# A change to a kernel

A Trainium2 kernel in raw Bass. Each change is traced through the code before it is run; then its result is given, and at the end why.

## The inputs

From the reference program:

~~~python
D_MODEL = 1024
BATCH = 1
SEQ = 512
DEPTH = 2
N_MIXERS = 3
D_FF = 2816
LN_EPS = 1e-5
ALPHA = (2 * DEPTH) ** 0.25
BETA = (8 * DEPTH) ** -0.25
GRID_W = 64
NA_HEADS = 16
NA_HEAD_DIM = D_MODEL // NA_HEADS
NA_ROWS = 8
NA_COLS = 16
NA_QB = 16
HGRN_HEAD_DIM = 128
HGRN_HEADS = D_MODEL // HGRN_HEAD_DIM
HGRN_CHUNK = 64
S5_GROUP_CH = 16
S5_STATE = 64
S5_GROUPS = D_MODEL // S5_GROUP_CH
S5_GROUP_BLOCK = 16
N_NA_LAYERS = (DEPTH + N_MIXERS - 1) // N_MIXERS
N_HGRN_LAYERS = (DEPTH + N_MIXERS - 2) // N_MIXERS
N_S5_LAYERS = (DEPTH + N_MIXERS - 3) // N_MIXERS
kernel_name = 'hybrid_na_hgrn2_s5_macaron_deepnorm_encoder'
_drawn_inputs = setup_inputs
def setup_inputs(seed: int = 0) -> dict:
    key = jax.random.key(seed)
    ks = jax.random.split(key, 24)
    d = D_MODEL
    def nrm(k, shape, s):
        return jax.random.normal(k, shape, jnp.float32) * s
    s5_shape = (N_S5_LAYERS, 2, S5_GROUPS, S5_STATE)
    n_idx = jnp.arange(S5_STATE, dtype=jnp.float32)
    return {
        'x': nrm(ks[0], (BATCH, SEQ, d), 1.0),
        'c': nrm(ks[1], (BATCH, d), 1.0),
        'ada_w': nrm(ks[2], (DEPTH, d, 9 * d), d ** -0.5),
        'ada_b': nrm(ks[3], (DEPTH, 9 * d), 0.01),
        'ln_g': 1.0 + nrm(ks[4], (DEPTH, 3, d), 0.01),
        'ln_b': nrm(ks[5], (DEPTH, 3, d), 0.01),
        'ffn_w_in': nrm(ks[6], (DEPTH, 2, d, 2 * D_FF), d ** -0.5),
        'ffn_w_out': nrm(ks[7], (DEPTH, 2, D_FF, d), BETA * D_FF ** -0.5),
        'na_w_qkv': nrm(ks[8], (N_NA_LAYERS, d, 3 * d), d ** -0.5),
        'na_rpb': nrm(ks[9], (N_NA_LAYERS, NA_HEADS, 2 * NA_ROWS - 1, 2 * NA_COLS - 1), 0.1),
        'na_w_out': nrm(ks[10], (N_NA_LAYERS, d, d), BETA * d ** -0.5),
        'hgrn_w_in': nrm(ks[11], (N_HGRN_LAYERS, d, 5 * d), d ** -0.5),
        'hgrn_lb_logits': nrm(ks[12], (2, DEPTH, d), 0.1),
        'hgrn_norm_g': 1.0 + nrm(ks[13], (N_HGRN_LAYERS, d), 0.01),
        'hgrn_w_out': nrm(ks[14], (N_HGRN_LAYERS, d, d), BETA * d ** -0.5),
        's5_a_re': -0.5 + nrm(ks[15], s5_shape, 0.01),
        's5_a_im': math.pi * n_idx + nrm(ks[16], s5_shape, 0.01),
        's5_log_dt': jax.random.uniform(ks[17], (N_S5_LAYERS, 2, S5_GROUPS), jnp.float32, math.log(1e-3), math.log(1e-1)),
        's5_b_re': nrm(ks[18], (N_S5_LAYERS, S5_GROUPS, S5_STATE, S5_GROUP_CH), (2 * S5_GROUP_CH) ** -0.5),
        's5_b_im': nrm(ks[19], (N_S5_LAYERS, S5_GROUPS, S5_STATE, S5_GROUP_CH), (2 * S5_GROUP_CH) ** -0.5),
        's5_c_re': nrm(ks[20], (N_S5_LAYERS, S5_GROUPS, S5_GROUP_CH, S5_STATE), S5_STATE ** -0.5),
        's5_c_im': nrm(ks[21], (N_S5_LAYERS, S5_GROUPS, S5_GROUP_CH, S5_STATE), S5_STATE ** -0.5),
        's5_d': nrm(ks[22], (N_S5_LAYERS, d), 1.0),
        's5_w_out': nrm(ks[23], (N_S5_LAYERS, d, 2 * d), BETA * d ** -0.5),
    }
def setup_inputs(seed=0):
    import zlib
    import numpy as np
    out = dict(_drawn_inputs(seed))
    spreads = {}
    factors = {'ada_b': 7.337, 'na_rpb': 8.0, 'hgrn_lb_logits': 8.0, 'hgrn_norm_g': 8.0}
    for name, (base, spread) in spreads.items():
        noise = np.random.default_rng([zlib.crc32(name.encode()), seed]).standard_normal(out[name].shape)
        drawn = base * np.exp(spread * noise) if base else spread * noise
        out[name] = jnp.asarray(drawn.astype(out[name].dtype))
    for name, factor in factors.items():
        out[name] = (out[name] * factor).astype(out[name].dtype)
    return out
~~~

## The kernel

This version passes the check below. Parts that the changes do not touch are left out, as marked.

~~~python
from contextlib import ExitStack
import concourse.bass as bass
from concourse import mybir
class Phase:
    def __init__(self, kind, iters, body, kt, ffn=None, layer=None, sub=None, half=None, tile0=0, mixer=None, last=False,
                 per_tile=1, ln=None):
        self.kind, self.iters, self.body, self.kt = kind, iters, body, kt
        self.ffn, self.layer, self.sub, self.half, self.tile0 = ffn, layer, sub, half, tile0
        self.mixer, self.last, self.per_tile, self.ln = mixer, last, per_tile, ln
        self.ada = None
class AdaRide:
    def __init__(self, n, ride0, layer, half0, start=0):
        self.n, self.ride0, self.layer, self.half0, self.start = n, ride0, layer, half0, start
P = 128
# ... lines 15 to 22 left out
T = 512
D = 1024
KT = D // P
F = 2816
FT = F // P
LAYERS = 2
# ... lines 29 to 38 left out
KEYS = ROWS * KW
# ... lines 40 to 47 left out
HG_BANK = [0, 1, 2, 0, 1]
MIX_OUT_BANK = [[0, 1, 2, 4], [5, 0, 1, 2]]
CH = 64
NCH = T // CH
HALF_PAIRS = [12, 10]
NLN = 6
PIPELINED = ("na", "hg")
DVE_CENTRED = 4
FIN_ACT = [2, 5, 7]
FIN_DVE = [0, 1, 3, 4, 6]
FIN_LAST = 7
FIN_BANK = [0, 1, 2, 3, 5, 6, 7, 4]
# ... lines 60 to 65 stand in the diff
BOOT_K0 = [0, 4, 6, 8]
BOOT_DVE = [8, 7, 7]
BOOT_BASE = [0, 7, 13]
BOOT_Q = 3
BOOT_STEPS = 19
X_BANK = [4, 5, 3]
class Semaphores:
    def __init__(self, sem):
        self.w_hi_done = sem("w_hi_done")
        self.w_lo_done = sem("w_lo_done")
        self.unit_done = sem("unit_done")
        self.pair_free = sem("pair_free")
        self.silu_done = sem("silu_done")
        self.g32_done = sem("g32_done")
# ... lines 80 to 85 stand in the diff
        self.zeroed = sem("zeroed")
        self.stat_done = sem("stat_done")
        self.mean_taken = sem("mean_taken")
        self.mean_spread = sem("mean_spread")
        self.mean_copied = sem("mean_copied")
        self.tok_done = sem("tok_done")
        self.var_done = sem("var_done")
        self.sd_done = sem("sd_done")
        self.rstd_spread = sem("rstd_spread")
        self.rstd_done = sem("rstd_done")
        self.cent_done = sem("cent_done")
        self.pool_cent_done = sem("pool_cent_done")
        self.norm_done = sem("norm_done")
        self.h_hi_done = sem("h_hi_done")
# ... lines 100 to 191 left out
def plan_phases():
    phases = []
    def add(**k):
# ... lines 195 to 215 left out
    for n, ph in enumerate(phases):
        ph.n = n
        ph.u0, ph.p0, ph.y0, ph.t0 = unit, pair, otile, stat
        ph.uses, ph.last_user = list(uses), list(last_user)
# ... lines 220 to 231 left out
def build(nc, x_in, c_in, ada_w, ada_b, ln_g, ln_b, ffn_w_in, ffn_w_out, na_w_qkv, na_rpb, na_w_out,
# ... lines 233 to 235 left out
    with ctx:
        def sb(name, shape, dt=F32, where=ctx):
            return where.enter_context(nc.sbuf_tensor(name, shape, dt))
        sb("lead", [P, 96])
        x = sb("x", [P, KT, T])
        h_hi = sb("h_hi", [P, KT, T], F32R)
        h_lo = sb("h_lo", [P, KT, T], F32R)
        raw = [sb(f"raw{s}", [P, KT, P]) for s in range(4)]
        w_hi = [sb(f"w_hi{s}", [P, KT, P], F32R) for s in range(4)]
        w_lo = [sb(f"w_lo{s}", [P, KT, P], F32R) for s in range(4)]
        zt = [sb(f"zt{i}", [P, T]) for i in range(2)]
        sq = sb("sq", [P, T])
# ... lines 248 to 250 left out
        tok = sb("tok", [P, 4, T // P])
        h32 = [sb(f"h32_{i}", [P, T]) for i in range(2)]
        ident = sb("ident", [P, P])
# ... lines 254 to 262 left out
        A = sb("A", [P, NLN, KT])
        B = sb("B", [P, NLN, KT])
# ... lines 265 to 290 left out
        with reg:
# ... lines 292 to 298 left out
            bias = [sb(f"bias{i}", [P, 3, KEYS], where=reg) for i in range(2)]
# ... lines 300 to 346 left out
        ps = ctx.enter_context(nc.psum_tensor("ps", [P, 8, 512], F32))
        flat = ps[:].rearrange("p b n -> p (b n)")
        S = Semaphores(lambda name: ctx.enter_context(nc.semaphore(name)))
# ... lines 350 to 380 left out
        def drive(eng, convert, finish, end, after, ride=None, tail=None, gather=None):
            for n, ph in enumerate(phases):
# ... lines 383 to 395 left out
                first = 1
                if ph.kind in PIPELINED:
                    steps(1)
                    steps(2)
                    first = 3
                if ph.ada is not None and ph.ada.start == 1:
                    steps(1)
                    first = 2
# ... lines 404 to 431 left out
        def _(sp):
            def load(ph, i, s):
                slot_free(sp, S.w_lo_done, ph, i, s)
                if ph.kind == "hg" and s == 4 and isinstance(i, int):
                    sp.wait_ge(S.unit_done, ph.u0)
# ... lines 437 to 453 left out
            def boot_load(q, row):
                k0, k1 = BOOT_K0[q], BOOT_K0[q + 1]
                src = ada[0, row, :, 0:2 * D].rearrange("p (m c) -> p m c", m=2)[:, :, k0 * P:k1 * P]
# ... lines 457 to 465 left out
                sp.dma_start(dst.rearrange("p (m c) -> p m c", m=2), src).then_inc(S.boot_loaded[b], 16)
# ... lines 467 to 494 left out
            for n, ph in enumerate(phases):
                if ph.kind == "na":
                    sp.wait_ge(S.tab_in, 16)
                    sp.wait_ge(S.unit_done, ph.u0)
                    tab_loads(0)
                if ph is phases[-1]:
                    sp.wait_ge(S.g_ready, phases[n - 1].p0 + 2 * phases[n - 1].iters)
                with sp.Fori(1, ph.iters) as i:
                    for s in range(ph.body):
                        load(ph, i, s)
                        if ph.ada is not None:
# ... lines 506 to 509 left out
                for s in range(4):
                    if nxt is not None and s < nxt.body:
                        load(nxt, 0, s)
                    if nxt is not None and nxt.ada is not None and nxt.ada.start == 0:
                        ada_loads(nxt, 0, s)
                if nxt is not None and nxt.body == 5:
                    load(nxt, 0, 4)
            for h in range(2):
                for dst, src in ((last_gain(h), ln_g), (last_shift(h), ln_b)):
                    row = src[LAYERS - 1, 2:3, h * HM:(h + 1) * HM]
                    sp.dma_start(dst, row.to_broadcast([P, HM])).then_inc(S.fin_in, 16)
# ... lines 521 to 525 left out
        def _(act):
            def convert(ph, i, s):
                act.wait_ge(S.w_loaded[s], lot(ph, i, s))
                slot_free(act, S.unit_done, ph, i, s)
                nc.scalar.activation(w_hi[s][:, 0:ph.kt, :], raw[s][:, 0:ph.kt, :], ACT.Copy).then_inc(S.w_hi_done, 1)
            def finish(ph, i, s):
                if ph.kind == "in" and s % 2 == 1:
                    pair = ph.p0 + s // 2 + i * 2
                    act.wait_ge(S.unit_done, unit_of(ph, i, s) + 1)
                    act.wait_ge(S.pair_free, pair + 1)
                    nc.scalar.activation(s_tmp[s // 2][:], ps[:, s - 1, :], ACT.Silu).then_inc(S.silu_done, 1)
# ... lines 537 to 545 stand in the diff
                    if s == 0:
                        act.wait_ge(S.unit_done, unit_of(ph, i, s) + 1)
                        if not (isinstance(i, int) and i == 0):
                            act.wait_ge(S.s_mm, i * 2)
                        nc.scalar.activation(q_sb[:, ::-1, ::-1].rearrange("p c r -> p r c"), ps[:, 0, :].rearrange("p (r c) -> p r c", r=ROWS),
                                             ACT.Copy, scale=HD ** -0.5).then_inc(S.q_ready, 1)
                        if not (isinstance(i, int) and i == 0):
                            keys_turned(i - 1)
# ... lines 554 to 568 left out
            def hgrn_step(ph, i, s):
                later = not (isinstance(i, int) and i == 0)
                bank = ps[:, HG_BANK[s], :]
                if s in (0, 1):
# ... lines 573 to 575 left out
                    nc.scalar.activation(f_sig[s][:], bank, ACT.Sigmoid).then_inc(S.ev_done, 1)
# ... lines 577 to 580 left out
                if s == 2:
# ... lines 582 to 585 left out
                    nc.scalar.activation(v_raw[:], bank, ACT.Copy).then_inc(S.ev_done, 1)
                    for d in range(2):
# ... lines 588 to 592 left out
                        nc.scalar.activation(lg[d][:], lg[d][:], ACT.Exp, scale=-1.0).then_inc(S.e2_done, 1)
                if s == 3:
# ... lines 595 to 599 left out
                    nc.scalar.activation(q_sig[:], bank, ACT.Sigmoid).then_inc(S.ev_done, 1)
# ... lines 601 to 604 left out
                if s == 4:
# ... lines 606 to 609 left out
                    nc.scalar.activation(gt_sig[:], bank, ACT.Sigmoid).then_inc(S.ev_done, 1)
# ... lines 611 to 631 left out
            def root(j, heads_gated):
# ... lines 633 to 636 left out
                nc.scalar.activation(hstat[:, 1], hstat[:, 0], ACT.Ln, bias=eps_col[:], scale=1.0 / P).then_inc(S.lnv_done, 1)
                act.wait_ge(S.lnv_done, j + 1)
                nc.scalar.activation(hstat[:, 1], hstat[:, 1], ACT.Exp, scale=-0.5).then_inc(S.hrstd_done, 1)
            def exponent(j, hp):
                act.wait_ge(S.neg_done, j * 2 + hp + 1)
                for cb in range(CB):
                    ins = nc.scalar.activation(p_sb[hp][:, cb], p_sb[hp][:, cb], ACT.Exp,
                                               bias=p_neg[hp][:, cb:cb + 1], accum_out=p_sum[hp][:, cb:cb + 1])
# ... lines 645 to 662 left out
            def make_h(n):
                def high(k):
                    act.wait_ge(S.norm_done, n * KT + k + 1)
                    nc.scalar.activation(h_hi[:, k, :], x[:, k, :], ACT.Identity, bias=B[:, n, k:k + 1],
                                         scale=A[:, n, k:k + 1]).then_inc(S.h_hi_done, 1)
                def whole(k):
                    if n * KT + k >= 2:
# ... lines 670 to 676 stand in the diff
                high(2)
                for k in range(3, KT):
                    high(k)
                    whole(k - 1)
                whole(KT - 1)
            def after(ph, nxt):
                if ph.kind != "out" or not ph.last:
                    return
                n = ph.ln
                if nxt is not None and nxt.body > 3:
                    convert(nxt, 0, 3)
                act.wait_ge(S.var_done, n + 1)
                nc.scalar.activation(tok[:, 2], tok[:, 2], ACT.Sqrt).then_inc(S.sd_done, 1)
                if n < NLN - 1:
                    act.wait_ge(S.mean_spread, n + 1)
                    act.wait_ge(S.cent_done, DVE_CENTRED * n + 1)
                    nc.scalar.activation(mean[:], ps[:, 6, :], ACT.Copy).then_inc(S.mean_copied, 1)
                    make_h(n + 1)
                else:
                    act.wait_ge(S.shift_done, 1)
                    for h in FIN_ACT:
                        act.wait_ge(S.fin_mm, FIN_TURNED[h])
                        nc.scalar.activation(out_half(h), ps[:, FIN_BANK[h], :], ACT.Identity, bias=tok[:, 1, h // 2:h // 2 + 1],
                                             scale=tok[:, 3, h // 2:h // 2 + 1]).then_inc(S.fin_scaled, 1)
            def x_across(k):
                act.wait_ge(S.xt_mm, k + 1)
                nc.scalar.activation(x[:, k, :], ps[:, X_BANK[k % 3], :], ACT.Copy, scale=ALPHA).then_inc(S.xt_done, 1)
            def boot_h(q):
                ks = range(BOOT_K0[q], BOOT_K0[q + 1])
                act.wait_ge(S.xt_done, ks[-1] + 1)
                for k in ks:
                    act.wait_ge(S.norm_done, k + 1)
                    nc.scalar.activation(h_hi[:, k, :], x[:, k, :], ACT.Identity, bias=B[:, 0, k:k + 1],
                                         scale=A[:, 0, k:k + 1]).then_inc(S.h_hi_done, 1)
                for k in ks:
                    if k >= 2:
                        act.wait_ge(S.h_ready, k - 1)
                    nc.scalar.activation(h32[k % 2][:], x[:, k, :], ACT.Identity, bias=B[:, 0, k:k + 1],
                                         scale=A[:, 0, k:k + 1]).then_inc(S.h32_done, 1)
# ... lines 716 to 733 left out
        def _(dve):
# ... lines 735 to 739 left out
            def convert(ph, i, s):
                dve.wait_ge(S.w_hi_done, unit_of(ph, i, s) + 1)
                nc.vector.tensor_tensor(w_lo[s][:, 0:ph.kt, :], raw[s][:, 0:ph.kt, :], w_hi[s][:, 0:ph.kt, :].bitcast(F32),
                                        ALU.subtract).then_inc(S.w_lo_done, 1)
            def finish(ph, i, s):
                if ph.kind == "in" and s % 2 == 1:
# ... lines 746 to 748 left out
                    nc.vector.tensor_tensor(g32[par][:], s_tmp[par][:], ps[:, s, :], ALU.mult).then_inc(S.pair_free, 1)
                    dve.wait_ge(S.pair_free, pair + 3)
                    nc.vector.tensor_scalar(g_hi[:, bass.ds(i * 2 + par, 1)], g32[par][:], 1.0, None, ALU.mult).then_inc(S.g_hi_done, 1)
                    dve.wait_ge(S.g_hi_done, pair + 1)
                    nc.vector.tensor_tensor(g_lo[:, bass.ds(i * 2 + par, 1)], g32[par][:],
                                            g_hi[:, bass.ds(i * 2 + par, 1)].bitcast(F32), ALU.subtract).then_inc(S.g_ready, 1)
                if ph.kind == "out" and s % ph.per_tile == ph.per_tile - 1:
# ... lines 756 to 758 left out
                    m = M[:, ph.ln, :]
                    bank = MIX_OUT_BANK[i][s] if ph.mixer is not None else 4 + j % 2
                    xo = x[:, bass.ds(tile, 1)]
                    if not ph.last:
                        if ph.ln > 0:
                            dve.wait_ge(S.x_ready, KT * ph.ln)
                        nc.vector.scalar_tensor_tensor(out=xo, in0=ps[:, bank, :], scalar=m[:, bass.ds(tile, 1)], in1=xo,
                                                       op0=ALU.mult, op1=ALU.add).then_inc(S.y_read, 1)
                    else:
                        if ph.ffn is None:
# ... lines 769 to 776 stand in the diff
                        elif 1 <= tile < KT - 1:
                            add_square(ph, tile - 1)
                if ph.kind == "na":
                    later = not (isinstance(i, int) and i == 0)
                    if s == 0 and later:
                        attend_0(i - 1)
                    if s == 1:
                        dve.wait_ge(S.unit_done, unit_of(ph, i, s) + 1)
# ... lines 785 to 794 left out
            def add_square(ph, tile):
                dve.wait_ge(S.zeroed, 2 * (ph.ln + 1))
                dve.wait_ge(S.qsum_done, tile + ph.t0 + 2)
                dve.wait_ge(S.sq_done, tile + ph.ln * KT + 1)
                nc.vector.tensor_tensor(qsum[:], qsum[:], sq[:], ALU.add).then_inc(S.qsum_done, 1)
# ... lines 800 to 809 left out
            def add_bias(j, hp):
# ... lines 811 to 823 left out
                nc.vector.tensor_scalar(p_neg[hp][:], p_max[hp][:], -1.0, None, ALU.mult).then_inc(S.neg_done, 1)
# ... lines 825 to 832 left out
            def attended(j):
# ... lines 834 to 837 left out
                nc.vector.tensor_scalar(ona_hi[:, bass.ds(j, 1)], zt[0][:], 1.0, None, ALU.mult).then_inc(S.o_hi_done, 1)
# ... lines 839 to 948 left out
            def normed(j):
                dve.wait_ge(S.hrstd_done, j + 1)
                blocks = lambda a: a.rearrange("p (b c) -> p b c", c=P)
# ... lines 952 to 954 left out
            def gated(j):
# ... lines 956 to 960 left out
                nc.vector.tensor_scalar(ohg_hi[:, bass.ds(j, 1)], on[:], 1.0, None, ALU.mult).then_inc(S.hhi_done, 1)
# ... lines 962 to 964 left out
            def ada_steps(slot, steps, k, w, row, last, arrived, free, width=HM):
                dve.wait_ge(*arrived)
                if k == 0:
                    if not (isinstance(slot, int) and slot == 0):
                        dve.wait_ge(S.acc_out_ready, slot)
                    nc.vector.tensor_scalar(acc[:, 0:width], w, c_silu[:, row:row + 1], None, ALU.mult).then_inc(S.ada_step, 1)
                    return
                dve.wait_ge(S.ada_step, steps + k)
                if k < last:
                    nc.vector.scalar_tensor_tensor(out=acc[:, 0:width], in0=w, scalar=c_silu[:, row:row + 1], in1=acc[:, 0:width],
                                                   op0=ALU.mult, op1=ALU.add).then_inc(S.ada_step, 1)
                    return
                if free is not None:
                    dve.wait_ge(*free)
                nc.vector.scalar_tensor_tensor(out=acc_out[:, 0:width], in0=w, scalar=c_silu[:, row:row + 1], in1=acc[:, 0:width],
                                               op0=ALU.mult, op1=ALU.add).then_inc(S.acc_out_ready, 1)
            def ride_ada(ph, i, s):
                ride = i + ph.ada.ride0
                free = (S.ada_reduced, BOOT_Q) if isinstance(ride, int) and ride == 0 else (S.squares_turned, ride)
# ... lines 984 to 994 left out
            def sum_ride(ph, i):
# ... lines 996 to 1003 left out
                nc.vector.tensor_reduce(ride_sums[:].rearrange("p i c m -> p i (c m)")[:, bass.ds(i - ph.ada.start, 1)],
                                        squares[:].rearrange("p (i n s) -> p i n s", i=1, s=SQ), AX.X, ALU.add).then_inc(S.ride_summed, 1)
            def take_mods(ph):
# ... lines 1007 to 1010 left out
                nc.vector.tensor_tensor(mods[:, layer].rearrange("p a b -> p (a b)")[:, c0:c1], ps[:, ROW_BANK, 0:n * HT],
                                        vec[:, layer, c0:c1], ALU.add).then_inc(S.mods_taken, 1)
                dve.wait_ge(S.mods_taken, ph.ada.n + 1)
            def boot_columns(q):
# ... lines 1015 to 1019 left out
                nc.vector.tensor_copy(B[:, 0, c], mods[:, 0, 0, c]).then_inc(S.norm_done, BOOT_K0[q + 1] - BOOT_K0[q])
            def columns(n, layer, sub):
# ... lines 1022 to 1026 left out
                col(nc.vector.tensor_scalar(t, sc, 1.0, None, ALU.add))
                col(nc.vector.tensor_tensor(A[:, n], g, t, ALU.mult))
                col(nc.vector.tensor_tensor(t, b, t, ALU.mult))
                col(nc.vector.tensor_tensor(B[:, n], t, sh, ALU.add))
            def scale(n, layer, sub):
                col(nc.vector.tensor_scalar(M[:, n], mods[:, layer, 3 * sub + 2], 1.0 if sub == 1 else 0.5, None, ALU.mult))
            def low_parts(n, k):
                dve.wait_ge(S.h32_done, n * KT + k + 1)
                nc.vector.tensor_tensor(h_lo[:, k, :], h32[k % 2][:], h_hi[:, k, :].bitcast(F32), ALU.subtract).then_inc(S.h_ready, 1)
            def after(ph, nxt):
                if ph.ada is not None:
                    take_mods(ph)
                    if ph.n == 0:
                        scale(0, 0, 0)
                    if ph.n == 2:
                        columns(1, 0, 1)
                        scale(1, 0, 1)
                        columns(2, 0, 2)
                        scale(2, 0, 2)
                    if ph.n == 7:
                        columns(3, 1, 0)
                        scale(3, 1, 0)
                    if ph.n == 8:
                        columns(4, 1, 1)
                        scale(4, 1, 1)
                    if ph.n == 11:
                        columns(5, 1, 2)
                        scale(5, 1, 2)
                if ph.kind != "out" or not ph.last:
                    return
                n = ph.ln
                def centre(k):
                    nc.vector.tensor_tensor(x[:, k, :], x[:, k, :], ps[:, 6, :], ALU.subtract).then_inc(S.cent_done, 1)
                def normalise(k):
                    if k < DVE_CENTRED:
# ... lines 1062 to 1068 stand in the diff
                dve.wait_ge(S.mean_taken, n + 1)
                nc.vector.tensor_tensor(tok[:, 1], tok[:, 0], tok[:, 0], ALU.mult).then_inc(S.tok_done, 1)
                dve.wait_ge(S.tok_done, 2 * n + 1)
                dve.wait_ge(S.stat_done, 2 * n + 2)
                nc.vector.scalar_tensor_tensor(out=tok[:, 2], in0=ps[:, 7, 0:blocks], scalar=EPS, in1=tok[:, 1],
                                               op0=ALU.add, op1=ALU.subtract).then_inc(S.tok_done, 1)
                dve.wait_ge(S.tok_done, 2 * n + 2)
                nc.vector.tensor_scalar(tok[:, 2], tok[:, 2], EPS, None, ALU.max).then_inc(S.var_done, 1)
                dve.wait_ge(S.sd_done, n + 1)
                nc.vector.reciprocal(tok[:, 3], tok[:, 2]).then_inc(S.rstd_done, 1)
                if n == NLN - 1:
                    finished()
                    return
# ... lines 1082 to 1089 stand in the diff
                    normalise(k)
                if nxt is not None and nxt.body > 3:
                    convert(nxt, 0, 3)
                for k in range(DVE_CENTRED, KT):
                    normalise(k)
                    low_parts(n + 1, k - DVE_CENTRED)
                for k in range(KT - DVE_CENTRED, KT - 2):
# ... lines 1097 to 1099 left out
            def finished():
                dve.wait_ge(S.rstd_done, NLN)
                nc.vector.scalar_tensor_tensor(out=tok[:, 1], in0=tok[:, 0], scalar=-1.0, in1=tok[:, 3],
                                               op0=ALU.mult, op1=ALU.mult).then_inc(S.shift_done, 1)
                dve.wait_ge(S.fin_in, 16 * 4)
                for m, h in enumerate(FIN_DVE):
                    dve.wait_ge(S.fin_mm, FIN_TURNED[h])
                    nc.vector.scalar_tensor_tensor(out=out_half(h), in0=ps[:, FIN_BANK[h], :], scalar=tok[:, 0, h // 2:h // 2 + 1],
                                                   in1=last_gain(h), op0=ALU.subtract, op1=ALU.mult).then_inc(S.fin_centred, 1)
                    dve.wait_ge(S.fin_centred, m + 1)
                    nc.vector.scalar_tensor_tensor(out=out_half(h), in0=out_half(h), scalar=tok[:, 3, h // 2:h // 2 + 1],
                                                   in1=last_shift(h), op0=ALU.mult, op1=ALU.add).then_inc(S.fin_ready[h], 1)
                h = FIN_LAST
                dve.wait_ge(S.fin_ready[h], 1)
                nc.vector.tensor_tensor(out_half(h), out_half(h), last_shift(h), ALU.add).then_inc(S.fin_ready[h], 1)
            nc.vector.memset(one[:], 1.0).then_inc(S.const_done, 1)
            nc.vector.memset(eps_col[:], EPS).then_inc(S.const_done, 1)
            nc.vector.memset(mean_w[:], 1.0 / D).then_inc(S.pair_free, 2)
            nc.vector.memset(hstat[:], 0.0).then_inc(S.y_read, 2)
            dve.wait_ge(S.const_done, 3)
            nc.vector.tensor_reduce(pick[:], ident[:].rearrange("p (q r) -> p r q", r=SQ), AX.X, ALU.add).then_inc(S.pick_done, 1)
# ... lines 1121 to 1170 left out
        def _(pool):
            nc.gpsimd.memset(ident[:], 0.0).then_inc(S.hconst, 1)
# ... lines 1173 to 1176 left out
            def restart_sums(n):
                if n > 0:
                    pool.wait_ge(S.stat_done, 2 * n)
# ... lines 1180 to 1231 left out
            def hgrn_constants():
# ... lines 1233 to 1236 left out
                for d in range(2):
                    first = (CH - 1) * d
                    nc.gpsimd.memset(keep[d][:].rearrange("p (c t) -> p c t", t=CH)[:, :, first:first + 1], 0.0).then_inc(S.hconst, 1)
                done = 5
                for d in range(2):
                    nc.gpsimd.memset(tri_f[:], 1.0).then_inc(S.hconst, 1)
                    done += 1
                    pool.wait_ge(S.hconst, done)
# ... lines 1245 to 1247 left out
                    pool.wait_ge(S.hconst, done)
# ... lines 1249 to 1255 left out
                    pool.wait_ge(S.hconst, done)
                    nc.gpsimd.tensor_copy(tri[d][:], tri_f[:]).then_inc(S.hconst, 1)
                    done += 1
                    pool.wait_ge(S.hconst, done)
                nc.gpsimd.memset(tri_f[:, 0:1], 0.0).then_inc(S.am_zero, 1)
            def both_ways(j):
# ... lines 1262 to 1264 left out
                nc.gpsimd.tensor_tensor(am_both[:], am[0][:], am[1][:], ALU.add).then_inc(S.am_summed, 1)
            def gates(i):
# ... lines 1267 to 1270 left out
                nc.gpsimd.tensor_tensor(q_raw[:], q_raw[:], q_sig[:], ALU.mult).then_inc(S.qs_done, 1)
# ... lines 1272 to 1274 left out
                nc.gpsimd.tensor_tensor(gt[:], gt_raw[:], gt_sig[:], ALU.mult).then_inc(S.gs_done, 1)
                for d in range(2):
# ... lines 1277 to 1283 left out
                    nc.gpsimd.tensor_tensor(part(qg[d][:]), part(e1[d][:]),
                                            gam[d][:, lo:lo + NCH - 1].rearrange("p (a b) -> p a b", b=1).to_broadcast([P, NCH - 1, CH]),
                                            ALU.mult).then_inc(S.qg_done, 1)
            first = True
            for ph in phases:
                if ph.kind == "na":
                    pool.wait_ge(S.unit_done, ph.u0)
# ... lines 1291 to 1294 left out
                if ph.kind == "hg":
                    pool.wait_ge(S.unit_done, ph.u0)
# ... lines 1297 to 1302 left out
                if ph.kind == "out" and ph.last:
                    if first:
                        restart_sums(0)
                        nc.gpsimd.memset(sq[:], 0.0).then_inc(S.qsum_done, 2)
                        nc.gpsimd.memset(zsum[:], 0.0).then_inc(S.zsum_done, 2)
                        pool.wait_ge(S.zsum_done, 2)
                        first = False
                    else:
                        restart_sums(ph.ln)
# ... lines 1312 to 1317 left out
                    if ph.ln < NLN - 1:
                        centre(ph)
                        next_residual(ph.ln)
# ... lines 1321 to 1323 left out
        def _(pe):
            def unit(ph, i, s, bank, hi, lo, first, start, stop, ready=None, at0=0, between=None):
                pe.wait_ge(S.w_lo_done, unit_of(ph, i, s) + 1)
                for k in range(ph.kt):
                    if ready is not None:
                        pe.wait_ge(ready[0], ready[1] + k + 1)
                    if between is not None and k == ph.kt - (2 if ph.mixer is None else 1):
                        between(ph)
                    a, b = hi[:, at0 + k, :], lo[:, at0 + k, :]
                    nc.tensor.matmul(ps[:, bank, :], w_hi[s][:, k, :], a, start=start and k == 0, stop=False)
                    nc.tensor.matmul(ps[:, bank, :], w_hi[s][:, k, :], b, start=False, stop=False)
# ... lines 1335 to 1341 stand in the diff
                        if k == joins:
                            pe.wait_ge(S.w_lo_done, ph.u0 + s + 1)
                            if free is not None and s % 2 == 0:
                                pe.wait_ge(S.pair_free, free + s // 2 + 1)
                        for at in range(0 if k == joins else k, k + 1 if k >= joins else 0):
                            nc.tensor.matmul(ps[:, bank, :], w_hi[s][:, at, :], h_hi[:, at, :], start=at == 0, stop=False)
                            nc.tensor.matmul(ps[:, bank, :], w_lo[s][:, at, :], h_hi[:, at, :], start=False, stop=False)
                for s, bank in enumerate(banks):
                    for k in range(KT):
                        if s == 0:
                            pe.wait_ge(S.h_ready, n * KT + k + 1)
                        ins = nc.tensor.matmul(ps[:, bank, :], w_hi[s][:, k, :], h_lo[:, k, :], start=False, stop=k == KT - 1)
                    ins.then_inc(S.unit_done, 1)
            def out_part(ph, s, ks, bank_free=None):
                hi, lo, ready = (ona_hi, ona_lo, S.o_ready) if ph.mixer == "na" else (ohg_hi, ohg_lo, S.ho_ready)
                bank = MIX_OUT_BANK[0][s]
                if ks[0] == 0:
                    pe.wait_ge(S.w_lo_done, ph.u0 + s + 1)
                    pe.wait_ge(*bank_free)
                for k in ks:
                    pe.wait_ge(ready, k + 1)
                    nc.tensor.matmul(ps[:, bank, :], w_hi[s][:, k, :], hi[:, k, :], start=k == 0, stop=False)
                    nc.tensor.matmul(ps[:, bank, :], w_hi[s][:, k, :], lo[:, k, :], start=False, stop=False)
# ... lines 1365 to 1378 stand in the diff
                if ph.ln == NLN - 1:
                    pe.wait_ge(S.zsum_done, ph.t0 + KT + 1)
                    token_sums(6, zsum, True)
                pe.wait_ge(S.qsum_done, ph.t0 + KT + 1)
                token_sums(7, qsum, True)
            def keep_busy(ph, times):
# ... lines 1385 to 1403 stand in the diff
                    kt = (h % 2) * HT + k
                    ins = nc.tensor.transpose(ps[:, FIN_BANK[h], k * P:(k + 1) * P], x[:, kt, (h // 2) * P:(h // 2 + 1) * P], ident[:])
                if ks[-1] == HT - 1:
                    ins.then_inc(S.fin_mm, 1)
            def last_statistics(ph):
                n = ph.ln
# ... lines 1410 to 1419 stand in the diff
                pe.wait_ge(S.mean_taken, n + 1)
                turned(5, range(HT))
                pe.wait_ge(S.var_done, n + 1)
                turned(6, range(HT))
                turned(7, range(HT))
            def reduce_boot(q):
                k0, n = BOOT_K0[q], BOOT_K0[q + 1] - BOOT_K0[q]
                column = lambda k: (k // n) * KT + k0 + k % n
                if q > 0:
                    b = (q - 1) * 4 + 3
                    pe.wait_ge(S.boot_loaded[b], 48)
                    pe.wait_ge(S.norm_done, k0)
# ... lines 1432 to 1439 left out
            def x_turned(h):
                pe.wait_ge(S.x_loaded[h], 16)
                for k in range(h * HT, (h + 1) * HT):
                    if k >= 3:
                        pe.wait_ge(S.xt_done, k - 2)
                    for t in range(T // P):
                        ins = nc.tensor.transpose(ps[:, X_BANK[k % 3], t * P:(t + 1) * P], x_tok[:, t, k * P:(k + 1) * P], ident[:])
                    ins.then_inc(S.xt_mm, 1)
            def boot_high(s, ks):
                pe.wait_ge(S.w_lo_done, s + 1)
                for k in ks:
                    pe.wait_ge(S.h_hi_done, k + 1)
                    nc.tensor.matmul(ps[:, s, :], w_hi[s][:, k, :], h_hi[:, k, :], start=k == 0, stop=False)
                    nc.tensor.matmul(ps[:, s, :], w_lo[s][:, k, :], h_hi[:, k, :], start=False, stop=False)
            def boot_low(s, ks):
                for k in ks:
                    pe.wait_ge(S.h_ready, k + 1)
                    ins = nc.tensor.matmul(ps[:, s, :], w_hi[s][:, k, :], h_lo[:, k, :], start=False, stop=k == KT - 1)
# ... lines 1458 to 1475 left out
            def keys(j):
# ... lines 1477 to 1479 left out
                for w in range(CB * 2):
                    src = v_win[:, w // 2].rearrange("p a b -> p (a b)")[:, (w % 2) * P:(w % 2 + 1) * P]
# ... lines 1482 to 1540 left out
            def hgrn(j, part):
                first = isinstance(j, int) and j == 0
                if part in (0, 1):
# ... lines 1544 to 1547 left out
                    bank = product_bank(j, d)
# ... lines 1549 to 1556 left out
                    for ch in range(NCH):
                        row, col = CH * (ch % 2), CH * ch
# ... lines 1559 to 1780 left out
~~~

## The check

Each version is built for the chip and then run in the instruction-level simulator with its race detector on. The run must end, and the outputs must be finite and agree with the reference within bounds. A version can fail by a data race, a semaphore race, a deadlock, NaN or inf, wrong values, a read of memory that it has not written, or a refusal by the build. The simulator fills memory that was never written with NaN and refuses most reads of bytes that still belong to an earlier tile.

## Change 1, to the kernel above

~~~diff
--- before.py
+++ after.py
@@ -60,6 +60,8 @@
 FIN_TURNED = [1, 3, 2, 4, 5, 6, 7, 8]
 HM = D // 2
 HT = HM // P
+TH = T // 2
+RSTD_BANK = [5, 7]
 ROW_BANK = 6
 MAX_RIDES = 6
 SQ = 32
@@ -80,6 +82,10 @@
         self.g_hi_done = sem("g_hi_done")
         self.g_ready = sem("g_ready")
         self.y_read = sem("y_read")
+        self.y_half = sem("y_half")
+        self.sq_half = sem("sq_half")
+        self.norm_half = sem("norm_half")
+        self.h_half = sem("h_half")
         self.zsum_done = sem("zsum_done")
         self.sq_done = sem("sq_done")
         self.qsum_done = sem("qsum_done")
@@ -537,9 +543,16 @@
                 if ph.kind == "out" and ph.last and s % ph.per_tile == ph.per_tile - 1:
                     j = s // ph.per_tile
                     tile = i * (ph.body // ph.per_tile) + j
-                    act.wait_ge(S.y_read, tile + ph.y0 + 3)
-                    act.wait_ge(S.qsum_done, tile + ph.t0 + 2)
-                    nc.scalar.activation(sq[:], x[:, bass.ds(tile, 1)], ACT.Square).then_inc(S.sq_done, 1)
+                    if isinstance(tile, int) and tile == KT - 1:
+                        act.wait_ge(S.y_half, ph.ln + 1)
+                        act.wait_ge(S.qsum_done, tile + ph.t0 + 2)
+                        nc.scalar.activation(sq[:, 0:TH], x[:, tile, 0:TH], ACT.Square).then_inc(S.sq_half, 1)
+                        act.wait_ge(S.y_read, tile + ph.y0 + 3)
+                        nc.scalar.activation(sq[:, TH:T], x[:, tile, TH:T], ACT.Square).then_inc(S.sq_done, 1)
+                    else:
+                        act.wait_ge(S.y_read, tile + ph.y0 + 3)
+                        act.wait_ge(S.qsum_done, tile + ph.t0 + 2)
+                        nc.scalar.activation(sq[:], x[:, bass.ds(tile, 1)], ACT.Square).then_inc(S.sq_done, 1)
                 if ph.kind == "out" and ph.last and s == 2 and isinstance(i, int) and i == ph.iters - 1:
                     nc.scalar.activation(warm[:], one[:], ACT.Sqrt)
                 if ph.kind == "na":
@@ -670,7 +683,10 @@
                         act.wait_ge(S.h_ready, n * KT + k - 1)
                     nc.scalar.activation(h32[k % 2][:], x[:, k, :], ACT.Identity, bias=B[:, n, k:k + 1],
                                          scale=A[:, n, k:k + 1]).then_inc(S.h32_done, 1)
-                high(0)
+                for t0, t1, ready, made in ((0, TH, (S.norm_half, n), S.h_half), (TH, T, (S.norm_done, n * KT + 1), S.h_hi_done)):
+                    act.wait_ge(*ready)
+                    nc.scalar.activation(h_hi[:, 0, t0:t1], x[:, 0, t0:t1], ACT.Identity, bias=B[:, n, 0:1],
+                                         scale=A[:, n, 0:1]).then_inc(made, 1)
                 whole(0)
                 high(1)
                 whole(1)
@@ -769,8 +785,13 @@
                             dve.wait_ge(S.x_ready, KT * ph.ln)
                         else:
                             dve.wait_ge(S.y_read, ph.y0 + 2)
-                        nc.vector.scalar_tensor_tensor(out=xo, in0=ps[:, bank, :], scalar=m[:, bass.ds(tile, 1)],
-                                                       in1=xo, op0=ALU.mult, op1=ALU.add).then_inc(S.y_read, 1)
+                        if isinstance(tile, int) and tile == KT - 1:
+                            for t0, t1, done in ((0, TH, S.y_half), (TH, T, S.y_read)):
+                                nc.vector.scalar_tensor_tensor(out=x[:, tile, t0:t1], in0=ps[:, bank, t0:t1], scalar=m[:, tile:tile + 1],
+                                                               in1=x[:, tile, t0:t1], op0=ALU.mult, op1=ALU.add).then_inc(done, 1)
+                        else:
+                            nc.vector.scalar_tensor_tensor(out=xo, in0=ps[:, bank, :], scalar=m[:, bass.ds(tile, 1)],
+                                                           in1=xo, op0=ALU.mult, op1=ALU.add).then_inc(S.y_read, 1)
                         if ph.mixer is None:
                             if not (isinstance(i, int) and tile == KT - 1):
                                 add_square(ph, tile)
@@ -1062,7 +1083,8 @@
                         dve.wait_ge(S.cent_done, DVE_CENTRED * n + k + 1)
                     else:
                         dve.wait_ge(S.pool_cent_done, (KT - DVE_CENTRED) * n + k - DVE_CENTRED + 1)
-                    nc.vector.tensor_tensor(x[:, k, :], x[:, k, :], ps[:, 7, :], ALU.mult).then_inc(S.norm_done, 1)
+                    halves = x[:, k, :].rearrange("p (h t) -> p h t", h=2)
+                    nc.vector.tensor_tensor(halves, halves, ps[:, RSTD_BANK[0]:RSTD_BANK[1] + 1:2, 0:TH], ALU.mult).then_inc(S.norm_done, 1)
                 blocks = T // P
                 dve.wait_ge(S.stat_done, 2 * n + 1)
                 nc.vector.tensor_copy(tok[:, 0], ps[:, 6, 0:blocks]).then_inc(S.mean_taken, 1)
@@ -1082,8 +1104,11 @@
                 dve.wait_ge(S.y_read, ph.y0 + KT + 2)
                 dve.wait_ge(S.mean_spread, n + 1)
                 centre(0)
-                dve.wait_ge(S.rstd_spread, n + 1)
-                normalise(0)
+                dve.wait_ge(S.cent_done, DVE_CENTRED * n + 1)
+                dve.wait_ge(S.rstd_spread, 2 * n + 1)
+                nc.vector.tensor_tensor(x[:, 0, 0:TH], x[:, 0, 0:TH], ps[:, RSTD_BANK[0], 0:TH], ALU.mult).then_inc(S.norm_half, 1)
+                dve.wait_ge(S.rstd_spread, 2 * n + 2)
+                nc.vector.tensor_tensor(x[:, 0, TH:T], x[:, 0, TH:T], ps[:, RSTD_BANK[1], 0:TH], ALU.mult).then_inc(S.norm_done, 1)
                 dve.wait_ge(S.mean_copied, n + 1)
                 for k in range(1, DVE_CENTRED):
                     centre(k)
@@ -1335,7 +1360,18 @@
                     ins = nc.tensor.matmul(ps[:, bank, :], w_lo[s][:, k, :], a, start=False, stop=stop and k == ph.kt - 1)
                 ins.then_inc(S.unit_done, 1)
             def first_units(ph, banks, n, free=None):
-                for k in range(KT):
+                pe.wait_ge(S.h_half, n)
+                for t0, t1 in ((0, TH), (TH, T)):
+                    if t0 > 0:
+                        pe.wait_ge(S.h_hi_done, n * KT + 1)
+                    for s, bank in enumerate(banks[:3]):
+                        if t0 == 0:
+                            pe.wait_ge(S.w_lo_done, ph.u0 + s + 1)
+                            if free is not None and s % 2 == 0:
+                                pe.wait_ge(S.pair_free, free + s // 2 + 1)
+                        nc.tensor.matmul(ps[:, bank, t0:t1], w_hi[s][:, 0, :], h_hi[:, 0, t0:t1], start=t0 == 0, stop=False)
+                        nc.tensor.matmul(ps[:, bank, t0:t1], w_lo[s][:, 0, :], h_hi[:, 0, t0:t1], start=False, stop=False)
+                for k in range(1, KT):
                     pe.wait_ge(S.h_hi_done, n * KT + k + 1)
                     for s, bank in enumerate(banks):
                         joins = 3 if s == 3 else 0
@@ -1365,14 +1401,14 @@
                     ins = nc.tensor.matmul(ps[:, bank, :], w_lo[s][:, k, :], hi[:, k, :], start=False, stop=k == KT - 1)
                 if ks[-1] == KT - 1:
                     ins.then_inc(S.unit_done, 1)
-            def token_sums(bank, src, first):
-                for b in range(T // P):
+            def token_sums(bank, src, first, blocks=range(T // P)):
+                for b in blocks:
                     ins = nc.tensor.matmul(ps[:, bank, b:b + 1], src[:, b * P:(b + 1) * P], mean_w[:, 0:1], start=first and b == 0,
                                            stop=not first and b == T // P - 1, skip_group_check=True)
                 return ins
-            def spread(bank, row):
-                for b in range(T // P):
-                    ins = nc.tensor.matmul(ps[:, bank, b * P:(b + 1) * P], tok[:, row, b:b + 1].to_broadcast([P, P]), ident[:],
+            def spread(bank, row, blocks=range(T // P), at=0):
+                for b in blocks:
+                    ins = nc.tensor.matmul(ps[:, bank, (b - at) * P:(b - at + 1) * P], tok[:, row, b:b + 1].to_broadcast([P, P]), ident[:],
                                            start=True, stop=True)
                 return ins
             def sums_of_seven(ph):
@@ -1385,19 +1421,26 @@
                 moving = ona_hi if ph.mixer == "na" else ohg_hi if ph.mixer == "hg" else g_hi
                 for _ in range(times):
                     nc.tensor.matmul(ps[:, 3, :], w_hi[0][:, 0, :], moving[:, 0, :], start=True, stop=True)
+            def last_sums(ph):
+                pe.wait_ge(S.y_half, ph.ln + 1)
+                token_sums(6, x[:, KT - 1, :], False, (0, 1))
+                pe.wait_ge(S.y_read, ph.y0 + KT + 2)
+                token_sums(6, x[:, KT - 1, :], False, (2, 3)).then_inc(S.stat_done, 1)
+                pe.wait_ge(S.sq_half, ph.ln + 1)
+                token_sums(7, sq, False, (0, 1))
+                pe.wait_ge(S.sq_done, (ph.ln + 1) * KT)
+                token_sums(7, sq, False, (2, 3)).then_inc(S.stat_done, 1)
             def statistics(ph):
                 n = ph.ln
                 pe.wait_ge(S.zsum_done, ph.t0 + KT + 1)
                 token_sums(6, zsum, True)
-                pe.wait_ge(S.y_read, ph.y0 + KT + 2)
-                token_sums(6, x[:, KT - 1, :], False).then_inc(S.stat_done, 1)
-                pe.wait_ge(S.sq_done, (n + 1) * KT)
-                token_sums(7, sq, False).then_inc(S.stat_done, 1)
+                last_sums(ph)
                 pe.wait_ge(S.mean_taken, n + 1)
                 spread(6, 0).then_inc(S.mean_spread, 1)
                 keep_busy(ph, 1)
                 pe.wait_ge(S.rstd_done, n + 1)
-                spread(7, 3).then_inc(S.rstd_spread, 1)
+                spread(RSTD_BANK[0], 3, (0, 1), 0).then_inc(S.rstd_spread, 1)
+                spread(RSTD_BANK[1], 3, (2, 3), 2).then_inc(S.rstd_spread, 1)
                 keep_busy(ph, 9)
             def turned(h, ks):
                 for k in ks:
@@ -1410,10 +1453,7 @@
                 pe.wait_ge(S.y_read, ph.y0 + KT + 1)
                 turned(0, range(HT))
                 turned(2, range(HT))
-                pe.wait_ge(S.y_read, ph.y0 + KT + 2)
-                token_sums(6, x[:, KT - 1, :], False).then_inc(S.stat_done, 1)
-                pe.wait_ge(S.sq_done, (n + 1) * KT)
-                token_sums(7, sq, False).then_inc(S.stat_done, 1)
+                last_sums(ph)
                 turned(1, range(HT))
                 turned(3, range(HT))
                 turned(4, range(HT))
~~~

### Trace

1. The hunks, in order.
 - Constants: `TH` = 256 and `RSTD_BANK` = [5, 7].
 - Semaphores: `y_half`, `sq_half`, `norm_half`, `h_half`.
 - ACT `finish`: the Square of tile 7 is cut into columns 0:256 and 256:512 of `sq`.
 - ACT `make_h`: `high(0)` becomes two halves, signalling `h_half` and then `h_hi_done`.
 - DVE `finish`: the residual add of tile 7 is cut, signalling `y_half` and then `y_read`.
 - DVE `normalise`: reads banks 5 and 7, 256 columns each. Tile 0 is done by two instructions.
 - PE `first_units`: k = 0 is done by halves on `banks[:3]`.
 - PE `token_sums` and `spread` take block lists; `last_sums` is new. `statistics` spreads to banks 5 and 7. `last_statistics` calls `last_sums`.

2. Is the split of tile 7 actually taken, and as often as its waits expect? It needs `isinstance(tile, int) and tile == KT - 1`. The old code already tests `isinstance(i, int) and i == ph.iters - 1`, and mixers index `MIX_OUT_BANK[i][s]` with Python integers, so the last trip is traced statically. ACT and DVE test the same condition. Each last out phase raises `y_half` once, so ln 0 gives 1 and ln 5 gives 6, which matches `ph.ln + 1`. `y_read` still rises once per tile. The driver is not printed.

3. ACT's two squares. The first waits `y_half` and `qsum_done >= 7 + t0 + 2`; the latter is the old count, met when tiles 0 to 6 are added, so the DVE's last read of `sq` is over. The second waits `y_read >= 7 + y0 + 3`. DVE raises `y_half` and `y_read` back to back and waits on nothing from ACT between them, so no cycle arises. `sq_half` rises once per ln and `sq_done` keeps eight per ln.

4. PSUM during the split add. DVE's second half still reads bank 5 (feed-forward, `4 + j % 2` with j = 1) or bank 2 (mixer, `MIX_OUT_BANK[1][3]`). Meanwhile PE, released by `y_half`, writes bank 6 in `token_sums(6, ..., (0, 1))`. These are different banks. Blocks 0 and 1 read x columns 0:256, exactly what `y_half` covers. Blocks 2 and 3 wait for `y_read`.

5. `last_sums` flags. Bank 6 was started by `token_sums(6, zsum, True)` and bank 7 by `sums_of_seven`. The calls with `first` False never start, and stop is raised at b = 3 only. The two `then_inc(S.stat_done, 1)` keep two increments per ln: DVE's `2 * n + 1` covers all four blocks of bank 6, and `2 * n + 2` all of bank 7. Both halves of `sq` are awaited before their blocks. In the last layer, `turned(4)` writes bank 5 after the `y_read` wait inside `last_sums`, so tile 7 has left that bank.

6. May the spread write bank 5? PE waited `y_read >= y0 + KT + 2`, hence every out tile in bank 5 has been read, including mixer tile 4. `rstd_done` also precedes it. Block 0 or 1 goes to columns 0:128 or 128:256 of bank 5; blocks 2 and 3 with `at=2` go to the same columns of bank 7. Each matmul has its own start and stop. A start clears bits, not data, by the Trainium skill's PSUM page, so the earlier 128 columns survive.

7. DVE reads of the spread. `rstd_spread` rises by 2 per ln. The waits are 2n+1 before bank 5 and 2n+2 before bank 7: for n = 0, 1 and 2; for n = 4, 9 and 10. While DVE reads bank 5, PE may write bank 7, a different bank. `normalise(k)` from k = 1 follows both waits. Its `ps[:, 5:8:2, 0:TH]` is [128, 2, 256], equal to `halves`; one input is in PSUM and the other in SBUF. The skill's advanced page allows one instruction to read several banks. The wait on `cent_done` that stood inside `normalise(0)` is restored explicitly.

8. Could PE overwrite bank 5 while later tiles normalise? `keep_busy` uses bank 3. Any unit that finishes must pass `h_hi_done >= n*KT + 8`, and ACT raises that after `norm_done` for k = 7, the last read of banks 5 and 7. Only a first unit itself placed in bank 5 could offend; the printed `HG_BANK` gives 0, 1, 2 and the in-phase evictions read `ps[:, s - 1, :]` and `ps[:, s, :]`, banks 0 to 3. The bank list of the na call is left out.

9. `make_h(n + 1)` waits `norm_half >= n + 1`, raised once per ln below 5. `h_half` then reaches n + 1, and `first_units` with that index waits for it. Boot uses `boot_h` and `boot_high`, so index 0 asks nothing. The second half waits `norm_done >= n*KT + 1`, which the second DVE half raises. `whole(0)` follows on ACT, so it reads both halves of x after that wait. `low_parts` waits for `h32_done`, and ACT is strict FIFO by the skill, with `h32` behind both halves, the same dependence as before.

10. `first_units` by hand. For s = 0, 1, 2: `w_lo_done` and, for s = 0 and 2, `pair_free` are awaited in the first pass. The removed k = 0 trip held those waits, so none is lost. From k = 1, s < 3 gives `range(k, k + 1)`; s = 3 runs `range(0, 4)` at k = 3 with its own waits and `start=at == 0`. Every product appears once.

11. The written bits in step 10. The first matmul on columns 0:256 has start and clears the bits of the whole 2 KiB bank. The w_lo half adds. Columns 256:512 then come with `start=False`: bits are clear, so the first overwrites and the second adds. No second start falls in that bank before k = 1, so no partial sum is lost. Values are right by the skill's zero-region rule.

12. Would a group check object? `token_sums` passes `skip_group_check=True` for a similar pattern; the new matmuls do not. If the check follows the bank, the group opened by the first half covers the second and stop at k = 7 closes it. If it follows exact addresses, columns 256:512 have no start. The skill does not say which, so this stays an open risk and not a finding.

13. Weighing. Counts, banks and removed waits all close on the printed lines. The riskiest new access is the matmul into columns 256:512 without start, which the whole-bank clear of the first `start=t0 == 0` matmul makes correct. Next is bank 5 for the spread, closed by the `y_read` wait in `last_sums`. The forecast is a pass, with a refusal over group checking as the main alternative.

Verdict before the run: it passes the check (chance of passing: 72 in 100).

### Result

The version passed the check.

## Why change 1 passed

A near version failed with a data race:

~~~text
PsumBankConflict: PSUM bank conflict (core 0): DVE READ(ps) and the earlier PE WRITE(ps) both use PSUM bank 7, partitions 0-31, and nothing orders them: the earlier instruction is PE instruction #1702 and engine DVE is only synchronized with PE instructions through #1700.
Prior Instruction I-8271 :  PE Matmult out=[dt.float32@ps_set+3968:[[4096, 128], [1, 128]]] in=[dt.float32@ident_set:[[128, 128], [1, 128]], dt.float32@tok_set+15:[[16, 128], [0, 128]]] start_tensor_calc=True stop_tensor_calc=True tile_size=(128, 128) tile_position=(0, 0)  update:S[rstd_spread]++1
[cut]
~~~

From that version to this one (the hunks that bear on the fault; one other is left out):

~~~diff
--- before.py
+++ after.py
@@ -62,4 +62,5 @@
 HT = HM // P
 TH = T // 2
+RSTD_BANK = [5, 7]
 ROW_BANK = 6
 MAX_RIDES = 6
@@ -1083,5 +1084,6 @@
                     else:
                         dve.wait_ge(S.pool_cent_done, (KT - DVE_CENTRED) * n + k - DVE_CENTRED + 1)
-                    nc.vector.tensor_tensor(x[:, k, :], x[:, k, :], ps[:, 7, :], ALU.mult).then_inc(S.norm_done, 1)
+                    halves = x[:, k, :].rearrange("p (h t) -> p h t", h=2)
+                    nc.vector.tensor_tensor(halves, halves, ps[:, RSTD_BANK[0]:RSTD_BANK[1] + 1:2, 0:TH], ALU.mult).then_inc(S.norm_done, 1)
                 blocks = T // P
                 dve.wait_ge(S.stat_done, 2 * n + 1)
@@ -1105,7 +1107,7 @@
                 dve.wait_ge(S.cent_done, DVE_CENTRED * n + 1)
                 dve.wait_ge(S.rstd_spread, 2 * n + 1)
-                nc.vector.tensor_tensor(x[:, 0, 0:TH], x[:, 0, 0:TH], ps[:, 7, 0:TH], ALU.mult).then_inc(S.norm_half, 1)
+                nc.vector.tensor_tensor(x[:, 0, 0:TH], x[:, 0, 0:TH], ps[:, RSTD_BANK[0], 0:TH], ALU.mult).then_inc(S.norm_half, 1)
                 dve.wait_ge(S.rstd_spread, 2 * n + 2)
-                nc.vector.tensor_tensor(x[:, 0, TH:T], x[:, 0, TH:T], ps[:, 7, TH:T], ALU.mult).then_inc(S.norm_done, 1)
+                nc.vector.tensor_tensor(x[:, 0, TH:T], x[:, 0, TH:T], ps[:, RSTD_BANK[1], 0:TH], ALU.mult).then_inc(S.norm_done, 1)
                 dve.wait_ge(S.mean_copied, n + 1)
                 for k in range(1, DVE_CENTRED):
@@ -1405,7 +1407,7 @@
                                            stop=not first and b == T // P - 1, skip_group_check=True)
                 return ins
-            def spread(bank, row, blocks=range(T // P)):
+            def spread(bank, row, blocks=range(T // P), at=0):
                 for b in blocks:
-                    ins = nc.tensor.matmul(ps[:, bank, b * P:(b + 1) * P], tok[:, row, b:b + 1].to_broadcast([P, P]), ident[:],
+                    ins = nc.tensor.matmul(ps[:, bank, (b - at) * P:(b - at + 1) * P], tok[:, row, b:b + 1].to_broadcast([P, P]), ident[:],
                                            start=True, stop=True)
                 return ins
@@ -1438,6 +1440,6 @@
                 keep_busy(ph, 1)
                 pe.wait_ge(S.rstd_done, n + 1)
-                spread(7, 3, (0, 1)).then_inc(S.rstd_spread, 1)
-                spread(7, 3, (2, 3)).then_inc(S.rstd_spread, 1)
+                spread(RSTD_BANK[0], 3, (0, 1), 0).then_inc(S.rstd_spread, 1)
+                spread(RSTD_BANK[1], 3, (2, 3), 2).then_inc(S.rstd_spread, 1)
                 keep_busy(ph, 9)
             def turned(h, ks):
~~~

The likeliest place to break was the overlap of DVE's first tile-0 multiply with PE's second spread. DVE starts reading after `dve.wait_ge(S.rstd_spread, 2 * n + 1)`, while PE may still be running `spread(RSTD_BANK[1], 3, (2, 3), 2)`. `RSTD_BANK = [5, 7]` keeps these in different banks: DVE reads bank 5, PE writes bank 7. The half of the spread in bank 7 is read only after the `rstd_spread` wait for `2 * n + 2`, and `normalise` reads both banks later still.

The near version put both halves in bank 7 and had the same two waits. The message's PE write `ps_set+3968` is 7 × 512 + 384, and `tok_set+15` is row 3, block 3: the last matmul of the second spread. DVE is synchronized only through #1700, two instructions before #1702, which fits the end of the first spread. The DVE instruction is cut from the message; it is likely the read of `ps[:, 7, 0:TH]`. Its columns were disjoint from that write.

The deciding rule is in both the message and the Trainium skill's PSUM page: two engines must be ordered per bank and 32-partition quadrant, not per address. The page reports a hardware error for a TensorE write against a VectorE read there. Neither version has a chip run shown.

The trace in hindsight. Step 7 decided it: "While DVE reads bank 5, PE may write bank 7, a different bank"; its wait values 1 and 2, then 9 and 10, recount correctly. 

Left-out lines carried step 2 (the driver), step 4 (DVE's `j`) and step 8 (the na bank list). Step 12's doubt was open; the pass settles that the check accepted the second-half matmuls without a start, and that the run met no race through step 8's unseen bank list. Step 11's argument rests on the skill's whole-bank clearing of bits, and the passing simulator run agrees with it; the chip was not run.

To carry over. When a spread into PSUM is cut into halves so that DVE can read one while PE writes the other, check that the halves lie in different banks, or that the read waits for both; disjoint columns of one bank do not suffice.
